# A change to a kernel

A Trainium2 kernel in raw Bass. Each change is traced through the code before it is run; then its result is given, and at the end why.

## The inputs

From the reference program:

~~~python
D_MODEL = 1024
BATCH = 1
SEQ = 512
DEPTH = 2
DEC_BATCH = 8
DEC_SEQ = 1
PAST_LEN = 4096
PAGE_SIZE = 128
D_MIX = 2 * D_MODEL
CONV_WIDTH = 4
CHUNK = 64
NORM_EPS = 1e-6
SSD_WIDTH = D_MIX // 2
SSD_HEAD_DIM = 64
SSD_HEADS = SSD_WIDTH // SSD_HEAD_DIM
SSD_GROUPS = 2
SSD_HPG = SSD_HEADS // SSD_GROUPS
SSD_STATE = 128
SSD_CONV_DIM = SSD_WIDTH + 2 * SSD_GROUPS * SSD_STATE
RET_WIDTH = D_MIX // 4
RET_HEADS = 4
RET_HEAD_DIM = RET_WIDTH // RET_HEADS
ROPE_BASE = 10000.0
LRU_WIDTH = D_MIX // 4
LRU_BLOCKS = 8
LRU_BLOCK_DIM = LRU_WIDTH // LRU_BLOCKS
LRU_C = 8.0
IN_WIDTH = SSD_WIDTH + SSD_CONV_DIM + SSD_HEADS + 4 * RET_WIDTH + 2 * LRU_WIDTH
PEER_KEYS = 128
PEER_EXPERTS = PEER_KEYS * PEER_KEYS
PEER_HEADS = 8
PEER_TOPK = 16
PEER_QUERY_DIM = 256
PEER_HALF = PEER_QUERY_DIM // 2
PEER_TOKEN_BLOCK = 256
kernel_name = 'hymba_ssd_retnet_rglru_peer_step'
~~~

The reference program's inputs, by name, type and shape:

~~~text
x_prompt: float32 [1, 512, 1024]
x_sample: float32 [8, 1, 1024]
state_ssd: float32 [2, 8, 16, 128, 64]
state_ssd_conv: float32 [2, 8, 3, 1536]
state_ret: float32 [2, 8, 4, 128, 128]
state_lru: float32 [2, 8, 512]
state_lru_conv: float32 [2, 8, 3, 512]
norm1_w: float32 [2, 1024]
w_in: float32 [2, 1024, 5648]
ssd_conv_w: float32 [2, 4, 1536]
ssd_conv_b: float32 [2, 1536]
ssd_dt_bias: float32 [2, 16]
ssd_a_log: float32 [2, 16]
ssd_d: float32 [2, 16]
ssd_norm_w: float32 [2, 1024]
lru_conv_w: float32 [2, 4, 512]
lru_conv_b: float32 [2, 512]
lru_wa: float32 [2, 8, 64, 64]
lru_ba: float32 [2, 512]
lru_wi: float32 [2, 8, 64, 64]
lru_bi: float32 [2, 512]
lru_lambda: float32 [2, 512]
w_out: float32 [2, 2048, 1024]
norm2_w: float32 [2, 1024]
peer_wq: float32 [2, 1024, 2048]
peer_keys: float32 [2, 8, 2, 128, 128]
peer_u: float32 [2, 16384, 1024]
peer_v: float32 [2, 16384, 1024]
final_norm_w: float32 [1024]
~~~

## The kernel

This version passes the check below. Parts that the changes do not touch are left out, as marked.

~~~python
from contextlib import ExitStack
import numpy as np
import concourse.bass as bass
from concourse import mybir
F32 = mybir.dt.float32
U32 = mybir.dt.uint32
ACT = mybir.ActivationFunctionType
ALU = mybir.AluOpType
AX = mybir.AxisListType
DEPTH, D, SEQ, NS = 2, 1024, 512, 8
T = SEQ + NS
HALF = T // 2
PAST = 4096
EPS = 1e-6
KT = D // 128
H_SSD, P_SSD, N_SSD = 16, 64, 128
H_RET, D_RET = 4, 128
KEYS, H_PEER, TOPK = 128, 8, 16
HC = 2 * H_PEER
SLOTS = H_PEER * TOPK
CH = 128
NCH = SEQ // CH
XBC, XR, KV, Q, Z, G, GATE = 0, 12, 16, 24, 28, 36, 40
NT = 44
Y_SSD, Y_RET, MIX = 16, 24, 28
UNITS = NT + 16 + 16
RING = 4
TILES_L = 1 + NT + 8 + 16
TT = T // 5
NB, BT = 13, T // 13
QUADS = BT // 4
GRP = 4
NG = KEYS // GRP
EARLY = NG // 2
TILE_PAIR = 2 * (BT // 4)
AB = BT
C_N1, C_N2, C_CW, C_CB, C_D, C_NW, C_BA, C_BI, C_LAM, NCOL = 0, 8, 16, 80, 96, 104, 112, 116, 120, 124
K_COS, K_SIN, K_PERM, K_ID, K_MASK, K_DM, K_GAM, K_TE, K_IOTA, K_ONE, K_FW, NCST = np.cumsum(
    [0, T, T, 128, 128, 128, 4 * CH, 4 * CH, 4, 128, 128, 8]).tolist()
CHEAD = 16
GAMMA_CH = [float((1.0 - 2.0 ** (-5 - h)) ** CH) for h in range(H_RET)]
GAMMA = [float(1.0 - 2.0 ** (-5 - h)) for h in range(H_RET)]
SCALE = D_RET ** -0.5
def decoder_step(nc, x, w, wdt, keys, u_tab, v_tab, cols, heads, cbuf, h0, wblk, s_ssd, s_ret, cst, gates, early,
                 y, o_ssd_p, o_ret_p, o_tail, o_cbuf, o_lru, o_ssd_s, o_ret_s):
    with ExitStack() as ctx:
        def sb(name, shape):
            return ctx.enter_context(nc.sbuf_tensor(name, shape, F32))
        def sem(name):
            return ctx.enter_context(nc.semaphore(name))
        xT = sb("xT", [128, KT, T])
        hT = sb("hT", [128, KT, T])
        ring = sb("ring", [128, RING, 8, 128])
        C = sb("C", [128, NCST])
        col = sb("col", [128, NCOL])
        head = sb("head", [H_SSD, 2])
        cb = sb("cb", [128, 16, 3, NS])
        cbn = sb("cbn", [128, 16, 3, NS])
# ... lines 59 to 64 left out
        c8 = sb("c8", [128, 6, 4])
        nA = sb("nA", [H_SSD, 1])
        PN = NT * T
        AN = PN + 11312
        AR = sb("AR", [128, AN])
        P = AR[:, 0:PN].rearrange("p (i t) -> p i t", t=T)
        top = [PN]
        def take(shape):
            n = int(np.prod(shape))
            ap = AR[:, top[0]:top[0] + n]
            top[0] += n
            assert top[0] <= AN, (top[0], AN)
            if len(shape) == 2:
                ap = ap.rearrange("p (a b) -> p a b", b=shape[1])
            if len(shape) == 3:
                ap = ap.rearrange("p (a b c) -> p a b c", b=shape[1], c=shape[2])
            return ap
# ... lines 82 to 87 left out
        sc = take((2, CH))
        mr = take((H_RET, CH))
        dec = take((2, 4, CH))
# ... lines 91 to 93 left out
        crow = take((4, CH))
        S = take((H_SSD, P_SSD))
# ... lines 96 to 103 left out
        RW = H_SSD * P_SSD + H_SSD + H_RET * D_RET
        tk_s = take((RW,))
        rm_s = take((RW,))
        st_s_t = [take((H_SSD, P_SSD)) for _ in range(2)]
        sr_s_t = [take((H_RET, D_RET)) for _ in range(2)]
        ab_s = take((H_SSD,))
        sdt = take((H_SSD,))
        rows_kept = take((4, T))
        R_CUM, R_NCUM, R_DT, R_TE = range(4)
        def row(i):
            return (rows_kept[0:H_SSD, i, :] if i < 4 else rows_tmp[0:H_SSD, i - 4, :])
# ... lines 115 to 117 left out
        U = [take((8, GRP * 128)) for _ in range(2)]
        gh = take((2, T))
        gijT = take((3, T))
        PEER = top[0]
# ... lines 122 to 141 left out
        V = [take((GRP, D)) for _ in range(2)]
        gt = [take((NB, GRP * BT)) for _ in range(2)]
        W = [take((GRP, T)) for _ in range(2)]
        ga = [take((GRP, T)) for _ in range(2)]
        PS = ctx.enter_context(nc.psum_tensor("PS", [128, 8, 512], F32))
        ident, ones = C[:, K_ID:K_ID + 128], C[:, K_ONE:K_ONE + 128]
        iota = C[:, K_IOTA:K_IOTA + 128]
        def halves(bank):
            return PS[:, bank:bank + 2, 0:HALF]
        def two(ap):
            return ap.rearrange("p (h t) -> p h t", h=2)
        def hs(i):
            return slice(i * HALF, (i + 1) * HALF)
        ld_x, ld_small, ld_keys = sem("ld_x"), sem("ld_small"), sem("ld_keys")
# ... lines 156 to 166 left out
        ck_s, ck_sc, ck_mr = sem("ck_s"), sem("ck_sc"), sem("ck_mr")
        ck_seg, ck_exp, ck_m = sem("ck_seg"), sem("ck_exp"), sem("ck_m")
        ck_y, ck_yr, ck_ye = sem("ck_y"), sem("ck_yr"), sem("ck_ye")
        ck_st, ck_S, st_p = sem("ck_st"), sem("ck_S"), sem("st_p")
        s_t, s_tk = sem("s_t"), sem("s_tk")
        s_rm, s_bc, s_new = sem("s_rm"), sem("s_bc"), sem("s_new")
        s_y, s_ye = sem("s_y"), sem("s_ye")
        ld_s, st_s = [sem("ld_s0"), sem("ld_s1")], [sem("st_s0"), sem("st_s1")]
        yn_y, yn_sq, yn_ss, yn_rt, yn_m = (sem(f"yn_{n}") for n in ("y", "sq", "ss", "rt", "m"))
        lr_p, lr_a, lr_t = sem("lr_p"), sem("lr_a"), sem("lr_t")
        lr_q, lr_r, lr_h = sem("lr_q"), sem("lr_r"), sem("lr_h")
# ... lines 178 to 191 left out
        def apart(eng):
            eng.sem_inc(passed, 1)
        class Order:
            def __init__(self, eng, s):
                self.eng, self.s, self.n, self.settled = eng, s, 0, 0
            def restart(self):
                assert self.settled == self.n
                apart(self.eng)
                self.eng.sem_clear(self.s)
                self.n = self.settled = 0
            def mark(self, ins):
                ins.then_inc(self.s, 1)
                self.n += 1
            def settle(self):
                self.eng.wait_ge(self.s, self.n)
                self.settled = self.n
            def then(self, ins):
                self.mark(ins)
                self.settle()
        H0, W0, Y0, GE0, ACC0, G0 = 2 * GRP, 2 * GRP, 2 * KT, 2, KT, AB // 4
        block = ctx.enter_context(nc.Block())
        @block.sync
        def _(sp):
            sp.dma_start(C[:, :], cst).then_inc(ld_x, 16)
            sp.dma_start(xT[:, :, :], x).then_inc(ld_x, 16)
            for s, n in ((w_free, RING), (pj_free, 2), (m_h, H0), (m_w, W0), (m_y, Y0), (m_gelu, GE0), (m_acc, ACC0),
                         (g_mm, G0), (g_cp, 2)):
                sp.sem_inc(s, n)
# ... lines 220 to 222 left out
            with sp.Fori(0, DEPTH) as l:
                def load_unit(g, s):
                    sp.dma_start(ring[:, s, :, :], w[l, g * RING + s]).then_inc(ld_w[s], 16)
# ... lines 226 to 243 left out
                def load_u(j, n, b):
                    sp.wait_ge(m_h, n * GRP + H0 - GRP)
                    sp.dma_start(U[b], u_tab[l, j]).then_inc(ld_u[b], 16)
                def load_gates_v(j, n, b):
                    sp.wait_ge(m_w, n * GRP + W0 - GRP)
                    sp.dma_start(gt[b], gates[:, :, bass.ds(j * GRP * BT, GRP * BT)].rearrange("n p c -> p n c")).then_inc(ld_g[b], 16)
                    sp.wait_ge(m_y, n * KT + Y0 - KT)
                    sp.dma_start(V[b], v_tab[l, j]).then_inc(ld_v[b], 16)
# ... lines 252 to 273 left out
                with sp.Fori(0, EARLY // 2) as i:
                    for b in range(2):
# ... lines 276 to 278 left out
                        load_gates_v(i * 2 + b, n, b)
            sp.wait_ge(n_h, KT * (2 * DEPTH + 1))
            sp.dma_start(y, hT[:, :, :]).then_inc(st_y, 16)
            sp.wait_ge(st_y, 16)
        @block.gpsimd
        def _(pool):
            with pool.Fori(0, DEPTH) as l:
                pool.wait_ge(m_acc, l * NG * KT + ACC0)
                apart(pool)
                for dst, src in ((col[:, :], cols[l]), (head[:, :], heads[l]), (cb[:, :, :, :], cbuf[l]),
                                 (lru0[:, :, :], h0[l]), (blk[:, :, :], wblk[l]), (wd[:, :, :], wdt[l])):
                    pool.dma_start(dst, src).then_inc(ld_small, 16)
                pool.wait_ge(act_x, 16 * l + 16 + 1)
                pool.wait_ge(rot_x, 8 * l + 8 + 1)
                pool.wait_ge(dt_r, l + 1)
                apart(pool)
                with pool.Fori(0, NS // 2) as i:
                    for b in range(2):
                        pool.wait_ge(st_s[b], 32 * (l * (NS // 2) + i) + 1)
                        apart(pool)
                        pool.dma_start(st_s_t[b], s_ssd[l, i * 2 + b]).then_inc(ld_s[b], 16)
                        pool.dma_start(sr_s_t[b], s_ret[l, i * 2 + b]).then_inc(ld_s[b], 16)
                pool.wait_ge(ck_0, l + 1)
                apart(pool)
                with pool.Fori(0, NCH) as c:
                    pool.wait_ge(ck_S, 7 * (l * NCH + c) + 1)
                    rows = hT[0:H_SSD, 0:4, 0:SEQ].rearrange("p i (c j) -> p i c j", j=CH)
                    pool.tensor_copy(crow[0:H_SSD, :, :], rows[:, :, c, :]).then_inc(ck_x, 1)
                pool.wait_ge(ck_S, 7 * NCH * (l + 1) + 1)
                apart(pool)
                pool.dma_start(o_ssd_p[l], S.rearrange("p a b -> p (a b)")).then_inc(st_p, 16)
                pool.dma_start(o_ret_p[l], Sr.rearrange("p a b -> p (a b)")).then_inc(st_p, 16)
                pool.wait_ge(st_p, 32 * l + 32)
                pool.sem_inc(states_out, 1)
                pool.wait_ge(lr_h, 3 * l + 3)
                apart(pool)
                pool.dma_start(o_tail[l], tail[:, :, :]).then_inc(st_small, 16)
                pool.dma_start(o_cbuf[l], cbn[:, :, :, :]).then_inc(st_small, 16)
                pool.dma_start(o_lru[l], lruo[:, :, :]).then_inc(st_small, 16)
                pool.wait_ge(x_mid, KT * l + KT)
                apart(pool)
                pool.dma_start(kT, keys[l]).then_inc(ld_keys, 16)
                pool.wait_ge(st_small, 48 * l + 48)
                pool.sem_inc(small_out, 1)
                pool.wait_ge(q_in, HC * l + HC)
                apart(pool)
                with pool.Fori(1, 5) as t:
                    pool.wait_ge(q_s, l * 5 + t + 1)
                    pool.tensor_copy(qs, qT.rearrange("p h (t c) -> p h t c", c=TT)[:, :, t, :]).then_inc(q_cp, 1)
            pool.wait_ge(st_p, 32 * DEPTH)
            pool.wait_ge(st_small, 48 * DEPTH)
        @block.tensor
        def _(pe):
            mm = pe.matmul
            def sums(src, bank, done, base):
                for k in range(KT):
                    pe.wait_ge(done, base + k + 1)
                    for h in range(2):
                        last = mm(PS[:, bank + h, 0:HALF], ones, src[:, k, hs(h)], start=(k == 0), stop=(k == KT - 1))
                return last
            def unit(l, g, s, b, k0, k1, src, first=True, final=True):
                pe.wait_ge(ld_w[s], (l * (UNITS // RING) + g) * 16 + 16)
                for h in range(2):
                    for k in range(8):
                        last = mm(PS[:, 2 * b + h, 0:HALF], ring[:, s, k, :], src[:, k0 + k, hs(h)],
                                  start=(first and k == 0), stop=(final and k == 7), skip_group_check=True)
                return last
            pe.wait_ge(ld_x, 32)
            with pe.Fori(0, DEPTH) as l:
# ... lines 348 to 356 left out
                def project(g, s):
                    pe.wait_ge(pj_free, tile0 + g * RING + s + 2)
                    unit(l, g, s, s % 2, 0, 8, hT).then_inc(pj, 1)
# ... lines 360 to 381 left out
                with pe.Fori(0, NS // RING) as i:
                    for s in range(RING):
                        n = l * NS + i * RING + s
                        b = s % 2
                        pe.wait_ge(s_rm, n + 1)
                        pe.wait_ge(s_new, n + 1)
                        pe.wait_ge(s_ye, n + 1)
                        one = C[0:NS, K_ONE:K_ONE + 128]
                        mm(PS[:, 7, 0:H_SSD], one, rm_s[0:NS, D:D + H_SSD], start=True, stop=True)
                        for g in range(2):
                            mm(PS[:, 4 + g, :], one, rm_s[0:NS, g * 512:(g + 1) * 512], start=True, stop=True)
                        mm(PS[:, 6, :], one, rm_s[0:NS, D + H_SSD:RW], start=True, stop=True).then_inc(s_bc, 1)
                        project(i + 8, s)
                        pe.wait_ge(s_new, n + 1 + 1)
                        cur = bass.ds(i * RING + s + SEQ, 1)
                        for j in range(8):
                            mm(PS[:, 7, H_SSD + j:H_SSD + j + 1], st_s_t[b][:, 2 * j:2 * j + 2, :], P[:, XBC + 10 + j // 4, cur],
                               start=True, stop=True, skip_group_check=True)
                        for h in range(H_RET):
                            last = mm(PS[:, 7, H_SSD + 8 + h:H_SSD + 9 + h], sr_s_t[b][:, h, :], P[:, Q + h, cur],
                                      start=True, stop=True, skip_group_check=True)
                        last.then_inc(s_y, 1)
                for s in range(RING):
                    project(10, s)
                pe.wait_ge(pj_free, tile0 + 1 + NT + 2)
                pe.wait_ge(s_ye, NS * (l + 1) + 1)
                apart(pe)
                with pe.Fori(0, NCH) as c:
# ... lines 410 to 426 left out
                    for h in range(H_RET):
                        last = mm(PS[:, 6, h * CH:(h + 1) * CH], xc[:, 12 + h, :], xc[:, 20 + h, :], start=True, stop=True)
                    last.then_inc(ck_s, 1)
                    def decays(q):
                        if q == 0:
# ... lines 432 to 436 left out
                        else:
                            pe.wait_ge(ck_exp, 8 * it + 2 * (q - 1))
                        seg, cum = 7 - q % 2, 2 + q % 2
                        mm(PS[:, seg, :], ident, C[:, K_MASK:K_MASK + CH].unsqueeze(1).to_broadcast([128, 4, CH]),
                           start=True, stop=False, skip_group_check=True)
                        for r in range(4):
                            h = 4 * q + r
                            pick = C[0:H_SSD, K_ID + h:K_ID + h + 1].to_broadcast([H_SSD, CH])
                            o = slice(r * CH, (r + 1) * CH)
                            mm(PS[:, seg, o], pick, crow[0:H_SSD, 0, :], start=False, stop=False, skip_group_check=True)
                            mm(PS[:, seg, o], crow[0:H_SSD, 1, :], pick, start=False, stop=(r == 3), skip_group_check=True)
                            last = mm(PS[:, cum, o], pick, crow[0:H_SSD, 0, :], start=True, stop=True)
                        last.then_inc(ck_seg, 1)
                    def outputs(q):
                        pe.wait_ge(ck_m, 12 * it + 3 * q + 3 + 1)
                        if q == 0:
                            pe.wait_ge(ck_tok, 4 * it + 3)
                        for r in range(4):
                            h = 4 * q + r
                            p0 = 64 * (h % 2)
                            o = PS[p0:p0 + 64, h // 8, (h // 2 % 4) * CH:(h // 2 % 4 + 1) * CH]
                            mm(o, vdt[:, h, :], dec[:, q % 2, r, :], start=True, stop=False, skip_group_check=True)
                            last = mm(o, S[:, h, :], ec[:, q % 2, r, :], start=False, stop=True, skip_group_check=True)
                        last.then_inc(ck_y, 1)
# ... lines 461 to 474 left out
                    last.then_inc(ck_yr, 1)
                    pe.wait_ge(ck_sc, it + 1)
                    pe.wait_ge(ck_exp, 8 * it + 8)
                    for g in range(2):
# ... lines 479 to 516 left out
                def scores(n, transposed):
                    pe.wait_ge(q_cp, n + 1)
                    pe.wait_ge(q_sc, n + 1)
                    pe.wait_ge(q_tr, transposed + 1)
                    for j in range(HC):
                        last = mm(PS[0:TT, 4 + j // 4, (j % 4) * KEYS:(j % 4 + 1) * KEYS], qs[:, j, :], kT[:, j, :], start=True, stop=True)
                    last.then_inc(q_s, 1)
                def product(n, b, e):
                    pe.wait_ge(m_gelu, n * GRP + e + GE0 - 1)
                    for h in range(2):
                        for k in range(KT):
                            last = mm(PS[:, 2 * (e % 2) + h, 0:HALF], U[b][:, k, e * 128:(e + 1) * 128],
                                      hT[:, k, hs(h)], start=(k == 0), stop=(k == KT - 1))
                    last.then_inc(m_h, 1)
                def products(n, b, loads):
                    pe.wait_ge(ld_u[b], 16 * loads)
                    for e in range(GRP):
                        product(n, b, e)
                def choice(t, more):
                    n = l * 5 + t
                    if more:
                        scores(n + 1, n)
                    for b in range(2):
                        products(l * NG + t * 2 + b, b, l * (NG // 2) + t + 1)
                    pe.wait_ge(q_g, n + 1 + 1)
                    if more:
                        pe.wait_ge(q_sc, n + 2 + 1)
                    for j in range(3):
                        last = pe.transpose(PS[:, 4, j * TT:(j + 1) * TT], gij[0:TT, j, :], C[0:TT, K_ID:K_ID + TT])
                    last.then_inc(q_tp, 1)
# ... lines 547 to 552 left out
                def gate_quad(n, q):
                    pe.wait_ge(g_cp, n + q + 1)
                    pe.wait_ge(g_ab, (n + q) * 8 + 8)
                    for r in range(4):
                        s = (4 * q + r) % AB
                        last = mm(PS[:, 5 + q % 2, r * KEYS:(r + 1) * KEYS], Bh[:, s, :], Ah[:, s, :], start=True, stop=True)
                    last.then_inc(g_mm, 1)
# ... lines 560 to 569 left out
                def results(n, b, loads):
                    pe.wait_ge(ld_v[b], 16 * loads)
                    pe.wait_ge(m_w, n * GRP + GRP + W0)
                    for d in range(KT):
                        pe.wait_ge(m_acc, n * KT + d + ACC0 - 1)
                        for h in range(2):
                            for e in range(GRP):
                                last = mm(PS[:, 4 + 2 * (d % 2) + h, 0:HALF], V[b][:, e, d * 128:(d + 1) * 128],
                                          W[b][:, e, hs(h)], start=(e == 0), stop=(e == GRP - 1))
                        last.then_inc(m_y, 1)
                u0, v0, ld0 = l * NG + EARLY, l * NG, l * (NG // 2)
                LATE = NG - EARLY
# ... lines 582 to 593 left out
        def _(act):
            A = act.activation
            own = Order(act, a_seq)
            def norm(m, ready, base):
                for k in range(KT):
                    act.wait_ge(ready, base + k + 1)
                    A(hT[:, k, :], xT[:, k, :], ACT.Square).then_inc(n_sq, 1)
                act.wait_ge(n_ss, m + 1)
                A(two(rs), halves(0), ACT.Sqrt, bias=eps[:, 0:1], scale=1.0 / D).then_inc(n_rt, 1)
            act.wait_ge(ld_x, 32)
            act.wait_ge(dt_q, 1)
            with act.Fori(0, DEPTH) as l:
# ... lines 606 to 608 left out
                act.wait_ge(pj, tile0 + 1)
                A(two(dtr[0:H_SSD, :]), PS[0:H_SSD, 6:8, 0:HALF], ACT.Copy).then_inc(dt_raw, 1)
                def take_tile(g, s, func, done):
                    act.wait_ge(pj, tile0 + g * RING + s + 2)
                    own.then(A(two(P[:, g * RING + s, :]), halves(2 * (s % 2)), func))
                    act.sem_inc(pj_free, 1)
                    act.sem_inc(w_free, 1)
                    act.sem_inc(done, 1)
                def activate(g, s, func):
                    act.wait_ge(conv, 16 * l + g * RING + s + 1)
                    A(P[:, g * RING + s, :], cv[:, s % 2, :], func).then_inc(act_x, 1)
                def group_loop(a, b, func, done, post=None, post_func=None):
                    with act.Fori(a, b) as g:
                        own.restart()
                        for s in range(RING):
                            take_tile(g, s, func, done)
                            if post is not None:
                                activate(g - post, s, post_func)
# ... lines 627 to 638 left out
                with act.Fori(0, NS // RING) as i:
                    own.restart()
                    for s in range(RING):
                        n = l * NS + i * RING + s
                        b = s % 2
                        take_tile(i + 8, s, ACT.Silu, mixin)
                        act.wait_ge(s_y, n + 1)
                        act.dma_start(o_ssd_s[l, i * RING + s], st_s_t[b].rearrange("p a b -> p (a b)")).then_inc(st_s[b], 16)
                        act.dma_start(o_ret_s[l, i * RING + s], sr_s_t[b].rearrange("p a b -> p (a b)")).then_inc(st_s[b], 16)
                        A(P[:, Y_SSD:Y_SSD + 12, bass.ds(i * RING + s + SEQ, 1)], PS[:, 7, H_SSD:H_SSD + 12].unsqueeze(2), ACT.Copy).then_inc(s_ye, 1)
                group_loop(10, 11, ACT.Gelu, mixin)
                act.wait_ge(ck_0, l + 1)
                act.wait_ge(act_x, 16 * l + 16 + 1)
                apart(act)
                with act.Fori(0, NCH) as c:
                    it = l * NCH + c
                    Pc = P[:, :, 0:SEQ].rearrange("p i (c j) -> p i c j", j=CH)
                    act.wait_ge(ck_S, 7 * it + 1)
                    A(xc[:, 0:12, :], Pc[:, XBC:XBC + 12, c, :], ACT.Copy).then_inc(ck_x, 1)
                    act.wait_ge(ck_t, it + 1)
                    act.wait_ge(ck_st, it + 1)
                    A(btok.rearrange("p a b -> p (a b)"), PS[:, 2, 0:2 * CH], ACT.Copy).then_inc(ck_atok, 1)
                    A(vtok.rearrange("p a b -> p (a b)"), PS[:, 4, :], ACT.Copy).then_inc(ck_atok, 1)
                    act.wait_ge(ck_s, it + 1)
                    act.wait_ge(ck_m, 12 * it + 1)
                    A(sc.rearrange("p a b -> p (a b)"), PS[:, 5, 0:2 * CH], ACT.Copy).then_inc(ck_sc, 1)
                    for q in range(4):
                        act.wait_ge(ck_seg, 4 * it + q + 1)
                        if q >= 2:
                            act.wait_ge(ck_y, 4 * it + q - 1)
                            act.wait_ge(ck_m, 12 * it + 3 * (q - 1) + 1)
                        A(dec[:, q % 2, :, :].rearrange("p a b -> p (a b)"), PS[:, 7 - q % 2, :], ACT.Exp).then_inc(ck_exp, 1)
                        A(ec[:, q % 2, :, :].rearrange("p a b -> p (a b)"), PS[:, 2 + q % 2, :], ACT.Exp).then_inc(ck_exp, 1)
                    act.wait_ge(ck_y, 4 * it + 4)
                    A(Pc[:, Y_SSD:Y_SSD + 8, c, :], PS[:, 0:2, :].rearrange("p b (i j) -> p (b i) j", j=CH), ACT.Copy).then_inc(ck_ye, 1)
                    act.wait_ge(ck_yr, it + 1)
                    A(Pc[:, Y_RET:Y_RET + 4, c, :], PS[:, 4, :].rearrange("p (i j) -> p i j", j=CH), ACT.Copy).then_inc(ck_ye, 1)
                for n in range(8):
                    i, j = n // 2, n % 2
# ... lines 678 to 680 left out
                act.wait_ge(ck_ye, 2 * NCH * (l + 1) + 1)
                act.wait_ge(s_ye, NS * (l + 1) + 1)
                A(P[:, 8:12, :], P[:, Y_RET:Y_RET + 4, :], ACT.Square).then_inc(yn_sq, 1)
                for k in range(8):
                    act.wait_ge(yn_y, 8 * l + k + 1)
                    A(P[:, k, :], P[:, Y_SSD + k, :], ACT.Square).then_inc(yn_sq, 1)
                act.wait_ge(yn_ss, 2 * l + 1)
                A(rr[:, :, 0:SEQ], PS[:, 0:4, :], ACT.Sqrt, bias=eps[:, 0:1], scale=1.0 / D_RET).then_inc(yn_rt, 1)
                A(rr[:, :, SEQ:T], PS[:, 6, 0:4 * NS].rearrange("p (h s) -> p h s", s=NS), ACT.Sqrt,
                  bias=eps[:, 0:1], scale=1.0 / D_RET).then_inc(yn_rt, 1)
                act.wait_ge(yn_ss, 2 * l + 2)
                A(two(rs), halves(4), ACT.Sqrt, bias=eps[:, 0:1], scale=1.0 / D).then_inc(yn_rt, 1)
# ... lines 693 to 696 left out
                act.wait_ge(lr_q, l + 1)
                A(lt, lt, ACT.Sqrt).then_inc(lr_r, 1)
                norm(2 * l + 1, x_mid, KT * l)
                for b in range(2):
                    act.wait_ge(st_s[b], 32 * (NS // 2) * (l + 1) + 1)
                apart(act)
                with act.Fori(0, 4) as g:
                    own.restart()
# ... lines 705 to 710 left out
                def early_gelu(j, e):
                    n = l * NG + j
                    act.wait_ge(m_h, n * GRP + e + 1 + H0)
                    act.wait_ge(a_out[e % 2], 16 * (2 * (l * EARLY + j) + e // 2) + 1)
                    A(two(gh[:, e % 2, :]), halves(2 * (e % 2)), ACT.Gelu).then_inc(m_gelu, 1)
                def take_scores(n):
                    act.wait_ge(q_s, n + 1 + 1)
                    A(s_sb[0:TT, :, :].rearrange("p a b -> p (a b)"), PS[0:TT, 4:8, :].rearrange("p a b -> p (a b)"), ACT.Copy).then_inc(q_sc, 1)
                def choice(t, more):
                    n = l * 5 + t
# ... lines 721 to 732 left out
                    o = gijT[:, :, 4 * TT:T] if not more else gijT.rearrange("p a (t c) -> p a t c", c=TT)[:, :, t, :]
                    A(o, PS[:, 4, 0:3 * TT].rearrange("p (a c) -> p a c", a=3), ACT.Copy).then_inc(q_tr, 1)
                act.wait_ge(q_in, HC * (l + 1))
                A(qs, qT[:, :, 0:TT], ACT.Copy).then_inc(q_cp, 1)
# ... lines 737 to 740 left out
                def gate_quad(n, q, b):
                    act.wait_ge(g_mm, n + q + 1 + G0)
                    o = 4 * (q % QUADS)
                    A(stage[b][:, :, o:o + 4].rearrange("p k t -> p t k"),
                      PS[:, 5 + q % 2, :].rearrange("p (t k) -> p t k", k=KEYS), ACT.Copy).then_inc(g_cp, 1)
                def store_gates(n, blk_i, b):
                    act.wait_ge(g_cp, n + 2)
                    act.dma_start(gates[blk_i], stage[b].rearrange("p k t -> p (k t)")).then_inc(g_out[b], 16)
# ... lines 749 to 774 left out
                        act.wait_ge(m_w, (l * NG + i) * GRP + e + W0 - 1)
                        A(two(gh[:, e % 2, :]), halves(2 * (e % 2)), ACT.Gelu).then_inc(m_gelu, 1)
            norm(2 * DEPTH, m_acc, DEPTH * NG * KT + ACC0 - KT)
            for b in range(2):
                act.wait_ge(st_s[b], 32 * DEPTH * (NS // 2) + 1)
        @block.vector
        def _(dve):
            own = Order(dve, v_seq)
            ts, tt, stt = dve.tensor_scalar, dve.tensor_tensor, dve.scalar_tensor_tensor
            def norm(m, w_col):
                dve.wait_ge(n_rt, m + 1)
                own.then(dve.reciprocal(rs, rs))
                for k in range(KT):
                    stt(hT[:, k, :], xT[:, k, :], w_col[:, k:k + 1], rs, ALU.mult, ALU.mult).then_inc(n_h, 1)
            def log1p_of(e, s, w, acc):
                own.then(ts(s, e, 2.0, None, ALU.add))
                own.then(dve.reciprocal(s, s))
                own.then(tt(s, e, s, ALU.mult))
                own.then(tt(w, s, s, ALU.mult))
                own.then(ts(acc, w, 1.0 / 17, None, ALU.mult))
                for k in (15, 13, 11, 9, 7, 5, 3):
                    own.then(stt(acc, acc, 1.0 / k, w, ALU.add, ALU.mult))
                own.then(stt(acc, acc, 1.0, s, ALU.add, ALU.mult))
            dve.memset(eps[:, :], EPS).then_inc(dt_q, 1)
            dve.wait_ge(ld_x, 32)
            with dve.Fori(0, DEPTH) as l:
                own.restart()
                tile0 = l * TILES_L
                dve.wait_ge(ld_small, 96 * l + 96)
# ... lines 804 to 858 left out
                with dve.Fori(0, 4) as i:
                    own.restart()
                    for j, t0 in enumerate((KV, Q)):
                        X = P[:, t0 + i, :]
# ... lines 863 to 870 left out
                own.then(ts(tk_s[0:NS, D + H_SSD:RW], PS[0:NS, 6, :], SCALE, None, ALU.mult))
                own.then(tt(tk_s[0:NS, 0:D].rearrange("p (h q) -> p h q", q=P_SSD), PS[0:NS, 4:6, :].rearrange("p b (h q) -> p (b h) q", q=P_SSD),
                            sdt[0:NS, :].unsqueeze(2).to_broadcast([NS, H_SSD, P_SSD]), ALU.mult))
                with dve.Fori(0, NS // 2) as i:
                    for b in range(2):
                        own.restart()
                        n = l * NS + i * 2 + b
                        cur = bass.ds(i * 2 + b + SEQ, 1)
                        s, r = st_s_t[b], sr_s_t[b]
                        dve.wait_ge(s_bc, n + 1)
                        ts(rm_s[0:NS, :], tk_s[0:NS, :], C[0:NS, bass.ds(i * 2 + b + K_ID, 1)], None, ALU.mult).then_inc(s_rm, 1)
                        dve.wait_ge(ld_s[b], 32 * (l * (NS // 2) + i + 1))
                        for h in range(H_RET):
                            own.mark(ts(r[:, h, :], r[:, h, :], GAMMA[h], None, ALU.mult))
                        dve.wait_ge(s_bc, n + 1 + 1)
                        own.then(dve.tensor_copy(ab_s, PS[:, 7, 0:H_SSD]))
                        own.then(tt(s, s, ab_s.unsqueeze(2).to_broadcast([128, H_SSD, P_SSD]), ALU.mult))
# ... lines 888 to 894 left out
                own.restart()
                dve.wait_ge(pj, tile0 + 1 + NT)
                own.then(dve.tensor_copy(hT[0:H_SSD, 0:4, 0:SEQ], rows_kept[0:H_SSD, :, 0:SEQ]))
                for b in range(2):
                    dve.wait_ge(st_s[b], 32 * (NS // 2) * (l + 1) + 1)
                    apart(dve)
                dve.wait_ge(states_out, l + 1)
                own.mark(dve.memset(S, 0.0))
# ... lines 903 to 906 left out
                with dve.Fori(0, NCH) as c:
# ... lines 908 to 910 left out
                    X = PS[:, 0:2, :].rearrange("p b (h q) -> p (b h) q", q=P_SSD)
# ... lines 912 to 915 left out
                    dve.sem_inc(ck_tok, 1)
                    tt(vdt, X, bc(tok[:, 0, :], P_SSD), ALU.mult).then_inc(ck_tok, 1)
                    tt(vend, X, bc(tok[:, 1, :], P_SSD), ALU.mult).then_inc(ck_tok, 1)
                    tt(kend, PS[:, 3, :].rearrange("p (h j) -> p h j", j=CH), bc(C[:, K_TE:K_TE + 4], CH), ALU.mult).then_inc(ck_tok, 1)
                    dve.wait_ge(ck_s, it + 1)
                    tt(mr, PS[:, 6, :].rearrange("p (h j) -> p h j", j=CH), C[:, K_DM:K_DM + 4 * CH].rearrange("p (h j) -> p h j", j=CH),
                       ALU.mult).then_inc(ck_mr, 1)
                    tt(xc[:, 20:24, :], xc[:, 20:24, :], C[:, K_GAM:K_GAM + 4 * CH].rearrange("p (h j) -> p h j", j=CH),
                       ALU.mult).then_inc(ck_mr, 1)
                    dve.wait_ge(ck_sc, it + 1)
                    for q in range(4):
                        g = q // 2
                        dve.wait_ge(ck_exp, 8 * it + 2 * q + 2)
                        dve.tensor_copy(cd[:, 4 * q:4 * q + 4].unsqueeze(2), ec[:, q % 2, :, CH - 1:CH]).then_inc(ck_m, 1)
                        dve.wait_ge(ck_m, 12 * it + 3 * q + 1 + 1)
                        tt(dec[:, q % 2, :, :], dec[:, q % 2, :, :], sc[:, g:g + 1, :].to_broadcast([128, 4, CH]), ALU.mult).then_inc(ck_m, 1)
                        tt(ec[:, q % 2, :, :], ec[:, q % 2, :, :], xc[:, 10 + g:11 + g, :].to_broadcast([128, 4, CH]), ALU.mult).then_inc(ck_m, 1)
                    dve.wait_ge(ck_st, it + 1 + 1)
                    own.then(tt(S, S, bc(cd, P_SSD), ALU.mult))
                    for g in range(2):
                        tt(S[:, 8 * g:8 * g + 8, :], S[:, 8 * g:8 * g + 8, :],
                           PS[:, (5, 2)[g], :].rearrange("p (h q) -> p h q", q=P_SSD), ALU.add).then_inc(ck_S, 1)
                    for h in range(H_RET):
                        stt(Sr[:, h, :], Sr[:, h, :], GAMMA_CH[h], PS[:, 3, h * CH:(h + 1) * CH], ALU.mult, ALU.add).then_inc(ck_S, 1)
                    dve.wait_ge(ck_S, 7 * it + 6 + 1)
                    dve.sem_inc(ck_S, 1)
                own.restart()
                dve.wait_ge(s_ye, NS * (l + 1) + 1)
                dve.wait_ge(ck_ye, 2 * NCH * (l + 1) + 1)
                dve.wait_ge(mixin, 16 * (l + 1))
# ... lines 946 to 955 left out
                for i in range(8):
                    stt(P[:, Z + i, :], P[:, Y_SSD + i, :], col[:, C_NW + i:C_NW + i + 1], rs, ALU.mult, ALU.mult).then_inc(yn_m, 1)
                flat = lambda ap: ap.rearrange("p a b -> p (a b)")
                dve.wait_ge(lr_t, 8 * l + 8)
# ... lines 960 to 977 left out
                with dve.Fori(0, 2) as g:
                    own.restart()
                    for m in range(RING):
                        dve.wait_ge(pj, tile0 + NT + 1 + g * RING + m + 1)
                        X = two(xT[:, g * RING + m, :])
# ... lines 983 to 987 left out
                with dve.Fori(0, 5) as t:
                    own.restart()
                    n = l * 5 + t
                    R = slice(0, TT)
# ... lines 992 to 1042 left out
                def gating(n, b, loads, early_loads=None):
                    dve.wait_ge(ld_g[b], 16 * loads)
                    if early_loads is not None:
                        dve.wait_ge(ld_a[b], 16 * early_loads)
                    dve.wait_ge(m_y, n * KT + Y0 - KT)
                    for e in range(GRP):
                        if early_loads is None:
                            dve.wait_ge(m_gelu, (n + EARLY) * GRP + e + 1 + GE0)
                        g = gh[:, e % 2, :] if early_loads is None else ga[b][:, e, :]
                        tt(W[b][:, e, :].rearrange("p (n c) -> p n c", c=BT), g.rearrange("p (n c) -> p n c", c=BT),
                           gt[b][:, :, e * BT:(e + 1) * BT], ALU.mult).then_inc(m_w, 1)
                def adding(n):
                    for d in range(KT):
                        dve.wait_ge(m_y, n * KT + d + 1 + Y0)
                        X = two(xT[:, d, :])
                        tt(X, X, halves(4 + 2 * (d % 2)), ALU.add).then_inc(m_acc, 1)
                n0, ld0 = l * NG, l * (NG // 2)
                LATE = NG - EARLY
# ... lines 1061 to 1077 left out
def kernel(**inputs):
# ... lines 1079 to 1081 left out
    def feat(a):
        return a.reshape(DEPTH, -1, 128).transpose(0, 2, 1)
# ... lines 1084 to 1118 left out
    ang = np.tile((inv[:, None] * pos[None, :]).astype(np.float32), (2, 1)).astype(np.float64)
    perm = np.zeros((128, 128))
    perm[np.arange(64) + 64, np.arange(64)] = -1.0
    perm[np.arange(64), np.arange(64) + 64] = 1.0
    j, k = np.arange(CH)[:, None], np.arange(CH)[None, :]
    mask = np.where(k >= j, 0.0, -1e30)
    lg = np.log(1.0 - 2.0 ** (-5.0 - np.arange(H_RET)))
    dm = np.stack([np.where(k >= j, np.exp((k - j) * g), 0.0) * SCALE for g in lg], axis=1).reshape(128, -1)
    gam = np.tile(np.concatenate([np.exp((np.arange(CH) + 1) * g) for g in lg])[None], (128, 1))
    te = np.stack([np.exp((CH - 1 - np.arange(CH)) * g) * SCALE for g in lg], axis=1)
    cst = np.concatenate([np.cos(ang), np.sin(ang), perm, np.eye(128), mask, dm, gam, te,
                          np.tile(np.arange(128.0)[None], (128, 1)), np.ones((128, 128))], axis=1).astype(np.float32)
# ... lines 1131 to 1136 left out
    args = {n: nc.dram_tensor(n, a.shape, F32, kind="ExternalInput").ap() for n, a in ins.items()}
    args["gates"] = nc.dram_tensor("gates", (NB, 128, KEYS * BT), F32, kind="Internal").ap()
    args["early"] = nc.dram_tensor("early", (EARLY, 128, GRP * T), F32, kind="Internal").ap()
    args |= {n: nc.dram_tensor(n, s, F32, kind="ExternalOutput").ap() for n, s in outs.items()}
# ... lines 1141 to 1154 left out
~~~

## The check

Each version is built for the chip and then run in the instruction-level simulator with its race detector on. The run must end, and the outputs must be finite and agree with the reference within bounds. A version can fail by a data race, a semaphore race, a deadlock, NaN or inf, wrong values, a read of memory that it has not written, or a refusal by the build. The simulator fills memory that was never written with NaN and refuses most reads of bytes that still belong to an earlier tile. The race detector takes semaphore waits and drains, with what follows from them, as order. Queue order serves between TensorE's matmuls and transposes, except in the row-tile case below; on another engine it does not order a compute instruction's write after an earlier compute instruction's read, whatever the distance. It also counts as data races, when nothing orders them, two engines on one PSUM bank and 32-partition quadrant, reads included; two matmuls from different row tiles of one tiling mode into one bank and quadrant; and two Pool instructions in which different Q7 cores both read or both write the same 16 partitions, the cores being counted from each operand's start partition. A wait on an engine's compute instruction covers its earlier compute instructions. Most reads of SBUF or PSUM bytes last written under another tensor's name are refused, padding included.

## Change 1, to the kernel above

~~~diff
--- before.py
+++ after.py
@@ -65,7 +65,7 @@
         c8 = sb("c8", [128, 6, 4])
         nA = sb("nA", [H_SSD, 1])
         PN = NT * T
-        AN = PN + 11312
+        AN = PN + 11360
         AR = sb("AR", [128, AN])
         P = AR[:, 0:PN].rearrange("p (i t) -> p i t", t=T)
         top = [PN]
@@ -104,8 +104,8 @@
         RW = H_SSD * P_SSD + H_SSD + H_RET * D_RET
         tk_s = take((RW,))
         rm_s = take((RW,))
-        st_s_t = [take((H_SSD, P_SSD)) for _ in range(2)]
-        sr_s_t = [take((H_RET, D_RET)) for _ in range(2)]
+        st_s_t = [take((H_SSD, P_SSD)) for _ in range(RING)]
+        sr_s_t = [take((H_RET, D_RET)) for _ in range(RING)]
         ab_s = take((H_SSD,))
         sdt = take((H_SSD,))
         rows_kept = take((4, T))
@@ -171,7 +171,7 @@
         s_t, s_tk = sem("s_t"), sem("s_tk")
         s_rm, s_bc, s_new = sem("s_rm"), sem("s_bc"), sem("s_new")
         s_y, s_ye = sem("s_y"), sem("s_ye")
-        ld_s, st_s = [sem("ld_s0"), sem("ld_s1")], [sem("st_s0"), sem("st_s1")]
+        ld_s, st_s = ([sem(f"{n}_s{i}") for i in range(RING)] for n in ("ld", "st"))
         yn_y, yn_sq, yn_ss, yn_rt, yn_m = (sem(f"yn_{n}") for n in ("y", "sq", "ss", "rt", "m"))
         lr_p, lr_a, lr_t = sem("lr_p"), sem("lr_a"), sem("lr_t")
         lr_q, lr_r, lr_h = sem("lr_q"), sem("lr_r"), sem("lr_h")
@@ -212,8 +212,8 @@
         block = ctx.enter_context(nc.Block())
         @block.sync
         def _(sp):
+            sp.dma_start(xT[:, :, :], x).then_inc(ld_x, 16)
             sp.dma_start(C[:, :], cst).then_inc(ld_x, 16)
-            sp.dma_start(xT[:, :, :], x).then_inc(ld_x, 16)
             for s, n in ((w_free, RING), (pj_free, 2), (m_h, H0), (m_w, W0), (m_y, Y0), (m_gelu, GE0), (m_acc, ACC0),
                          (g_mm, G0), (g_cp, 2)):
                 sp.sem_inc(s, n)
@@ -292,12 +292,12 @@
                 pool.wait_ge(rot_x, 8 * l + 8 + 1)
                 pool.wait_ge(dt_r, l + 1)
                 apart(pool)
-                with pool.Fori(0, NS // 2) as i:
-                    for b in range(2):
-                        pool.wait_ge(st_s[b], 32 * (l * (NS // 2) + i) + 1)
+                with pool.Fori(0, NS // RING) as i:
+                    for b in range(RING):
+                        pool.wait_ge(st_s[b], 32 * (l * (NS // RING) + i) + 1)
                         apart(pool)
-                        pool.dma_start(st_s_t[b], s_ssd[l, i * 2 + b]).then_inc(ld_s[b], 16)
-                        pool.dma_start(sr_s_t[b], s_ret[l, i * 2 + b]).then_inc(ld_s[b], 16)
+                        pool.dma_start(st_s_t[b], s_ssd[l, i * RING + b]).then_inc(ld_s[b], 16)
+                        pool.dma_start(sr_s_t[b], s_ret[l, i * RING + b]).then_inc(ld_s[b], 16)
                 pool.wait_ge(ck_0, l + 1)
                 apart(pool)
                 with pool.Fori(0, NCH) as c:
@@ -382,23 +382,22 @@
                 with pe.Fori(0, NS // RING) as i:
                     for s in range(RING):
                         n = l * NS + i * RING + s
-                        b = s % 2
                         pe.wait_ge(s_rm, n + 1)
                         pe.wait_ge(s_new, n + 1)
-                        pe.wait_ge(s_ye, n + 1)
                         one = C[0:NS, K_ONE:K_ONE + 128]
-                        mm(PS[:, 7, 0:H_SSD], one, rm_s[0:NS, D:D + H_SSD], start=True, stop=True)
                         for g in range(2):
                             mm(PS[:, 4 + g, :], one, rm_s[0:NS, g * 512:(g + 1) * 512], start=True, stop=True)
-                        mm(PS[:, 6, :], one, rm_s[0:NS, D + H_SSD:RW], start=True, stop=True).then_inc(s_bc, 1)
+                        mm(PS[:, 6, :], one, rm_s[0:NS, D + H_SSD:RW], start=True, stop=True)
+                        pe.wait_ge(s_ye, n + 1)
+                        mm(PS[:, 7, 0:H_SSD], one, rm_s[0:NS, D:D + H_SSD], start=True, stop=True).then_inc(s_bc, 1)
                         project(i + 8, s)
                         pe.wait_ge(s_new, n + 1 + 1)
                         cur = bass.ds(i * RING + s + SEQ, 1)
                         for j in range(8):
-                            mm(PS[:, 7, H_SSD + j:H_SSD + j + 1], st_s_t[b][:, 2 * j:2 * j + 2, :], P[:, XBC + 10 + j // 4, cur],
+                            mm(PS[:, 7, H_SSD + j:H_SSD + j + 1], st_s_t[s][:, 2 * j:2 * j + 2, :], P[:, XBC + 10 + j // 4, cur],
                                start=True, stop=True, skip_group_check=True)
                         for h in range(H_RET):
-                            last = mm(PS[:, 7, H_SSD + 8 + h:H_SSD + 9 + h], sr_s_t[b][:, h, :], P[:, Q + h, cur],
+                            last = mm(PS[:, 7, H_SSD + 8 + h:H_SSD + 9 + h], sr_s_t[s][:, h, :], P[:, Q + h, cur],
                                       start=True, stop=True, skip_group_check=True)
                         last.then_inc(s_y, 1)
                 for s in range(RING):
@@ -437,14 +436,12 @@
                         else:
                             pe.wait_ge(ck_exp, 8 * it + 2 * (q - 1))
                         seg, cum = 7 - q % 2, 2 + q % 2
-                        mm(PS[:, seg, :], ident, C[:, K_MASK:K_MASK + CH].unsqueeze(1).to_broadcast([128, 4, CH]),
-                           start=True, stop=False, skip_group_check=True)
                         for r in range(4):
                             h = 4 * q + r
                             pick = C[0:H_SSD, K_ID + h:K_ID + h + 1].to_broadcast([H_SSD, CH])
                             o = slice(r * CH, (r + 1) * CH)
-                            mm(PS[:, seg, o], pick, crow[0:H_SSD, 0, :], start=False, stop=False, skip_group_check=True)
-                            mm(PS[:, seg, o], crow[0:H_SSD, 1, :], pick, start=False, stop=(r == 3), skip_group_check=True)
+                            mm(PS[:, seg, o], pick, crow[0:H_SSD, 0, :], start=True, stop=False, skip_group_check=True)
+                            mm(PS[:, seg, o], crow[0:H_SSD, 1, :], pick, start=False, stop=True, skip_group_check=True)
                             last = mm(PS[:, cum, o], pick, crow[0:H_SSD, 0, :], start=True, stop=True)
                         last.then_inc(ck_seg, 1)
                     def outputs(q):
@@ -640,12 +637,11 @@
                     own.restart()
                     for s in range(RING):
                         n = l * NS + i * RING + s
-                        b = s % 2
                         take_tile(i + 8, s, ACT.Silu, mixin)
                         act.wait_ge(s_y, n + 1)
-                        act.dma_start(o_ssd_s[l, i * RING + s], st_s_t[b].rearrange("p a b -> p (a b)")).then_inc(st_s[b], 16)
-                        act.dma_start(o_ret_s[l, i * RING + s], sr_s_t[b].rearrange("p a b -> p (a b)")).then_inc(st_s[b], 16)
                         A(P[:, Y_SSD:Y_SSD + 12, bass.ds(i * RING + s + SEQ, 1)], PS[:, 7, H_SSD:H_SSD + 12].unsqueeze(2), ACT.Copy).then_inc(s_ye, 1)
+                        act.dma_start(o_ssd_s[l, i * RING + s], st_s_t[s].rearrange("p a b -> p (a b)")).then_inc(st_s[s], 16)
+                        act.dma_start(o_ret_s[l, i * RING + s], sr_s_t[s].rearrange("p a b -> p (a b)")).then_inc(st_s[s], 16)
                 group_loop(10, 11, ACT.Gelu, mixin)
                 act.wait_ge(ck_0, l + 1)
                 act.wait_ge(act_x, 16 * l + 16 + 1)
@@ -659,9 +655,6 @@
                     act.wait_ge(ck_st, it + 1)
                     A(btok.rearrange("p a b -> p (a b)"), PS[:, 2, 0:2 * CH], ACT.Copy).then_inc(ck_atok, 1)
                     A(vtok.rearrange("p a b -> p (a b)"), PS[:, 4, :], ACT.Copy).then_inc(ck_atok, 1)
-                    act.wait_ge(ck_s, it + 1)
-                    act.wait_ge(ck_m, 12 * it + 1)
-                    A(sc.rearrange("p a b -> p (a b)"), PS[:, 5, 0:2 * CH], ACT.Copy).then_inc(ck_sc, 1)
                     for q in range(4):
                         act.wait_ge(ck_seg, 4 * it + q + 1)
                         if q >= 2:
@@ -697,8 +690,8 @@
                 act.wait_ge(lr_q, l + 1)
                 A(lt, lt, ACT.Sqrt).then_inc(lr_r, 1)
                 norm(2 * l + 1, x_mid, KT * l)
-                for b in range(2):
-                    act.wait_ge(st_s[b], 32 * (NS // 2) * (l + 1) + 1)
+                for b in range(RING):
+                    act.wait_ge(st_s[b], 32 * (NS // RING) * (l + 1) + 1)
                 apart(act)
                 with act.Fori(0, 4) as g:
                     own.restart()
@@ -775,8 +768,8 @@
                         act.wait_ge(m_w, (l * NG + i) * GRP + e + W0 - 1)
                         A(two(gh[:, e % 2, :]), halves(2 * (e % 2)), ACT.Gelu).then_inc(m_gelu, 1)
             norm(2 * DEPTH, m_acc, DEPTH * NG * KT + ACC0 - KT)
-            for b in range(2):
-                act.wait_ge(st_s[b], 32 * DEPTH * (NS // 2) + 1)
+            for b in range(RING):
+                act.wait_ge(st_s[b], 32 * DEPTH * (NS // RING) + 1)
         @block.vector
         def _(dve):
             own = Order(dve, v_seq)
@@ -871,15 +864,15 @@
                 own.then(ts(tk_s[0:NS, D + H_SSD:RW], PS[0:NS, 6, :], SCALE, None, ALU.mult))
                 own.then(tt(tk_s[0:NS, 0:D].rearrange("p (h q) -> p h q", q=P_SSD), PS[0:NS, 4:6, :].rearrange("p b (h q) -> p (b h) q", q=P_SSD),
                             sdt[0:NS, :].unsqueeze(2).to_broadcast([NS, H_SSD, P_SSD]), ALU.mult))
-                with dve.Fori(0, NS // 2) as i:
-                    for b in range(2):
+                with dve.Fori(0, NS // RING) as i:
+                    for b in range(RING):
                         own.restart()
-                        n = l * NS + i * 2 + b
-                        cur = bass.ds(i * 2 + b + SEQ, 1)
+                        n = l * NS + i * RING + b
+                        cur = bass.ds(i * RING + b + SEQ, 1)
                         s, r = st_s_t[b], sr_s_t[b]
                         dve.wait_ge(s_bc, n + 1)
-                        ts(rm_s[0:NS, :], tk_s[0:NS, :], C[0:NS, bass.ds(i * 2 + b + K_ID, 1)], None, ALU.mult).then_inc(s_rm, 1)
-                        dve.wait_ge(ld_s[b], 32 * (l * (NS // 2) + i + 1))
+                        ts(rm_s[0:NS, :], tk_s[0:NS, :], C[0:NS, bass.ds(i * RING + b + K_ID, 1)], None, ALU.mult).then_inc(s_rm, 1)
+                        dve.wait_ge(ld_s[b], 32 * (l * (NS // RING) + i + 1))
                         for h in range(H_RET):
                             own.mark(ts(r[:, h, :], r[:, h, :], GAMMA[h], None, ALU.mult))
                         dve.wait_ge(s_bc, n + 1 + 1)
@@ -895,8 +888,8 @@
                 own.restart()
                 dve.wait_ge(pj, tile0 + 1 + NT)
                 own.then(dve.tensor_copy(hT[0:H_SSD, 0:4, 0:SEQ], rows_kept[0:H_SSD, :, 0:SEQ]))
-                for b in range(2):
-                    dve.wait_ge(st_s[b], 32 * (NS // 2) * (l + 1) + 1)
+                for b in range(RING):
+                    dve.wait_ge(st_s[b], 32 * (NS // RING) * (l + 1) + 1)
                     apart(dve)
                 dve.wait_ge(states_out, l + 1)
                 own.mark(dve.memset(S, 0.0))
@@ -918,6 +911,8 @@
                     tt(vend, X, bc(tok[:, 1, :], P_SSD), ALU.mult).then_inc(ck_tok, 1)
                     tt(kend, PS[:, 3, :].rearrange("p (h j) -> p h j", j=CH), bc(C[:, K_TE:K_TE + 4], CH), ALU.mult).then_inc(ck_tok, 1)
                     dve.wait_ge(ck_s, it + 1)
+                    tt(sc, PS[:, 5, 0:2 * CH].rearrange("p (a b) -> p a b", b=CH),
+                       C[:, K_MASK:K_MASK + CH].unsqueeze(1).to_broadcast([128, 2, CH]), ALU.mult).then_inc(ck_sc, 1)
                     tt(mr, PS[:, 6, :].rearrange("p (h j) -> p h j", j=CH), C[:, K_DM:K_DM + 4 * CH].rearrange("p (h j) -> p h j", j=CH),
                        ALU.mult).then_inc(ck_mr, 1)
                     tt(xc[:, 20:24, :], xc[:, 20:24, :], C[:, K_GAM:K_GAM + 4 * CH].rearrange("p (h j) -> p h j", j=CH),
@@ -928,7 +923,7 @@
                         dve.wait_ge(ck_exp, 8 * it + 2 * q + 2)
                         dve.tensor_copy(cd[:, 4 * q:4 * q + 4].unsqueeze(2), ec[:, q % 2, :, CH - 1:CH]).then_inc(ck_m, 1)
                         dve.wait_ge(ck_m, 12 * it + 3 * q + 1 + 1)
-                        tt(dec[:, q % 2, :, :], dec[:, q % 2, :, :], sc[:, g:g + 1, :].to_broadcast([128, 4, CH]), ALU.mult).then_inc(ck_m, 1)
+                        stt(dec[:, q % 2, :, :], dec[:, q % 2, :, :], 1.0, sc[:, g:g + 1, :].to_broadcast([128, 4, CH]), ALU.min, ALU.mult).then_inc(ck_m, 1)
                         tt(ec[:, q % 2, :, :], ec[:, q % 2, :, :], xc[:, 10 + g:11 + g, :].to_broadcast([128, 4, CH]), ALU.mult).then_inc(ck_m, 1)
                     dve.wait_ge(ck_st, it + 1 + 1)
                     own.then(tt(S, S, bc(cd, P_SSD), ALU.mult))
@@ -1121,7 +1116,7 @@
     perm[np.arange(64) + 64, np.arange(64)] = -1.0
     perm[np.arange(64), np.arange(64) + 64] = 1.0
     j, k = np.arange(CH)[:, None], np.arange(CH)[None, :]
-    mask = np.where(k >= j, 0.0, -1e30)
+    mask = np.where(k >= j, 1.0, 0.0)
     lg = np.log(1.0 - 2.0 ** (-5.0 - np.arange(H_RET)))
     dm = np.stack([np.where(k >= j, np.exp((k - j) * g), 0.0) * SCALE for g in lg], axis=1).reshape(128, -1)
     gam = np.tile(np.concatenate([np.exp((np.arange(CH) + 1) * g) for g in lg])[None], (128, 1))
~~~

### Trace

1. Hunks in order.
 - `AN` grows by 48 floats per partition. `st_s_t` and `sr_s_t` go from 2 to `RING` = 4 buffers each, and `ld_s` and `st_s` from 2 to 4 semaphores each.
 - SP: the loads of `C` and `xT` swap places; both add to `ld_x`.
 - Pool state loop: 2 trips of 4 instead of 4 of 2.
 - PE step loop: the banks 4, 5 and 6 broadcasts move ahead of the `s_ye` wait; bank 7 goes last and carries `s_bc`; buffer index `b` becomes `s`.
 - `decays`: the mask matmul goes; each 128-column piece now starts with `start=True`.
 - ACT steps: the bank 7 copy moves ahead of the two stores. ACT chunks: the `sc` copy goes, with its waits on `ck_s` and `ck_m`. Final `st_s` waits are resized.
 - DVE: state loop resized; `sc` is now a masked multiply out of bank 5; `dec` is clamped by `ALU.min` with 1.0 before the multiply.
 - Host: the mask becomes 1/0.

2. Space. The step buffers are `tk_s` and `rm_s` (2 × 1552 = 3104), `st_s_t` 4096, `sr_s_t` 2048, `ab_s` and `sdt` 32: 9280 floats. With `rows_kept` at 4 × 520 = 2080 this is 11360, exactly the new constant. Old steps need 6208, and 6208 + 2080 = 8288 is under 11312, so another family overlaid on this region set the old peak. The printed `sc`, `S`, `crow` and others cannot fit beside the steps in 11312, which supports an overlay. The rewinding lines are left out, but the sum matches and `AR` grows only 192 bytes.

3. Does the wider step region hit live overlaid bytes? Before loading, Pool waits `act_x` 16l+17, `rot_x` 8l+9 and `dt_r` l+1, the ends of convolution, rotation and decay-row work. Afterwards DVE waits `st_s[b]` for every `b` before `memset(S, 0.0)`; ACT waits `ck_0` before it writes `xc`, and Pool waits it before `crow`. The `ck_0` increment lies in lines left out. Later ACT again waits all four `st_s` before `apart(act)`. The guards cover all four buffers, not just the old two.

4. `st_s` counts. Each buffer is stored twice a layer, 32 each time. Pool at l=0, i=0 needs 1; at i=1 needs 33; at l=1, i=0 needs 65; at l=1, i=1 needs 97. DVE's layer end needs 64(l+1)+1 = 65, then 129; ACT's final wait is 32·2·2+1 = 129. All agree with a starting value of 1. Who gives that 1 to `st_s[2]` and `st_s[3]`? The priming lines are left out; a loop over the list primes four as it did two. No printed line names only two.

5. `ld_s`: both loads give 32. DVE waits 32(2l+i+1): 32, 64, 96, 128. Since the second pair for a slot is issued only after the store wait, and that follows DVE's use, only the full count can satisfy each wait. The Trainium skill's DMA page says that only the full increment means all data landed; 32 is the full sum of both DMAs.

6. PE step order. Are banks 4–6 safe before `s_ye`? Their reader is DVE. At n=0 `s_rm` comes after the `own.then` reads of banks 4–6 into `tk_s`. At n=3 and n=7, `s_new` n+1 closes the previous step's DVE reads. ACT's tile copies in this loop use `halves(2 * (s % 2))`, banks 0–3. Bank 7, which ACT reads, stays behind `s_ye` n+1. DVE waits `s_bc` n+2 before reading; the increment is now on the last of the four matmuls, and matmuls complete in order, so it covers banks 4–6 and the `rm_s` reads.

7. Could that order hang? Step n's `s_ye` wait needs ACT's copy for n−1, which needs `s_y` of n−1, already issued. ACT's `take_tile` needs `project(i + 8, s)`, which PE issues before `s_y`. No circle.

8. Stores after the ACT copy: ACT still waits `s_y` n+1, which follows PE's wait on `s_new` n+2 and its own state reads, so the DMA reads finished states. Anything that used `s_ye` to mean "stored" would be hit, but reuse of the buffers goes through `st_s`.

9. `ld_x`: printed users wait for 32, so load order is immaterial.

10. `decays` without the mask. For each r, `start=True` writes piece r, then `start=False` adds. `start=True` clears bits of the whole bank, as the Trainium skill's PSUM page states, but not data; pieces 0..r−1 are complete and are never added to again. The second matmul finds its own bits set. The cumulative bank is a different one. Sums are right: row j, column k holds cum_k − cum_j.

11. Unmasked Exp. For k<j the exponent is positive and can be large, possibly past 88, giving inf in `dec`. Does it become NaN? `stt(..., 1.0, ..., ALU.min, ALU.mult)` clamps to 1 first, then multiplies by `sc`, which is exactly 0 there. For k≥j the factor is at most about 1, so the clamp costs rounding only. PE reads `dec` only behind `ck_m` 12it+3q+4, after the multiply. Whether inf actually arises depends on inputs not printed, and it would stand only in scratch.

12. The mask orientation: the old `ident` matmul placed C[j, k]; the new multiply uses C[j, k] on the bank 5 scores, in the layout multiplied into `dec` before. The operands are [128, 2, 128] throughout, with one PSUM input. Legal.

13. `sc` hazards. The write follows DVE's `ck_s` wait; reads follow `dve.wait_ge(ck_sc, it + 1)`. Write after the prior chunk's read, same engine: `own.then(tt(S, S, ...))` waits on a later DVE instruction, which covers the `dec` multiplies. PE's rewrite of bank 5 waits `ck_sc`, now set by the actual reader. One incrementer, 1 per chunk: values 1..8.

14. What did the removed ACT waits also order? The first `dec` and `ec` writes of a chunk: `act.wait_ge(ck_S, 7 * it + 1)` covers DVE's previous chunk, and the earlier `ck_y` 4it+4 wait covers PE's reads. `ck_sc` also used to imply that ACT had read banks 2 and 4. The state matmuls additionally wait `ck_exp` 8it+8, later on ACT. The q=0 guard for bank 2 is in lines left out; `ck_atok` exists for that reader.

15. Weighing: nothing printed fails. The riskiest new access is the unmasked Exp, closed by the `ALU.min` clamp ahead of the zeroed `sc`; next is priming of the two new `st_s`, unseen. The forecast is a pass, with leftover doubt on inf in scratch and on hidden guards.

Verdict before the run: it passes the check (chance of passing: 70 in 100).

### Result

The version produced NaN or inf.

~~~text
NonfiniteError: dt.float32@PS_set+3584:[[4096, 128], [1, 512]]_acted has 2368 nonfinite elements, 3.61328125%
~~~

## Trying a fix

`PS` holds 4096 floats per partition, so `PS_set+3584` is 7·512, the start of bank 7, and the 512 columns are the whole bank. The instruction is ACT's `Exp` from `PS[:, 7 - q % 2, :]` into `dec`, for an even `q`; 2368 of its 65536 results are nonfinite. Change 1 drops the mask matmul from `decays`, so entries with k<j hold cum_k − cum_j > 0, and past about 88 fp32 `Exp` overflows. Step 11 foresaw inf but judged it harmless: the `ALU.min` clamp runs on DVE afterwards, while the check refuses the activation itself. The exponent must be bounded before `Exp`. ACT can do so while it reads the bank, with `Relu` of the negated sum, so neither the mask matmul nor another engine's access is needed. The same line serves bank 6 for odd `q`.

~~~diff
--- before.py
+++ after.py
@@ -650,4 +650,5 @@
                     it = l * NCH + c
                     Pc = P[:, :, 0:SEQ].rearrange("p i (c j) -> p i c j", j=CH)
+                    own.restart()
                     act.wait_ge(ck_S, 7 * it + 1)
                     A(xc[:, 0:12, :], Pc[:, XBC:XBC + 12, c, :], ACT.Copy).then_inc(ck_x, 1)
@@ -661,5 +662,7 @@
                             act.wait_ge(ck_y, 4 * it + q - 1)
                             act.wait_ge(ck_m, 12 * it + 3 * (q - 1) + 1)
-                        A(dec[:, q % 2, :, :].rearrange("p a b -> p (a b)"), PS[:, 7 - q % 2, :], ACT.Exp).then_inc(ck_exp, 1)
+                        seg = dec[:, q % 2, :, :].rearrange("p a b -> p (a b)")
+                        own.then(A(seg, PS[:, 7 - q % 2, :], ACT.Relu, scale=-1.0))
+                        A(seg, seg, ACT.Exp, scale=-1.0).then_inc(ck_exp, 1)
                         A(ec[:, q % 2, :, :].rearrange("p a b -> p (a b)"), PS[:, 2 + q % 2, :], ACT.Exp).then_inc(ck_exp, 1)
                     act.wait_ge(ck_y, 4 * it + 4)
~~~

`Exp` now sees −relu(−x) = min(x, 0), so `dec` is at most about 1, and exponents for k≥j are unchanged. `own.then` orders the in-place read after the `Relu` write; `own.restart()` clears `a_seq` each chunk, so its waits count 1 to 4 every trip. `ck_exp` still gains two per `q`. The remaining risk is a hidden bank guard that relied on ACT setting `ck_sc`, or an overlay conflict later; a pass is more likely. Chance of passing: 77 in 100.

The patched version passed the check.

The run confirms that bounding the exponent before `Exp` removes the nonfinite result; the patched version was not run on a chip. The patch removes the inf that the check refuses and keeps the mask matmul out. It costs one more ACT instruction and wait per `q`, and an `own.restart()` per chunk. The `ALU.min` clamp on `dec` is now redundant, since `Exp` sees no positive input. That the left-out bank guards hold is supported by this run alone.

## Why change 1 failed

The rule comes from the check: "NaN or inf" fails a version, and the message applies this to an activation's own result, before any output is compared. Before the change, the −1e30 that the mask matmul put into the bank for k<j kept `Exp` at 0 there.

On a chip, by the arithmetic, min(inf, 1) = 1 times an `sc` of 0 gives 0, so likely only the checker objects (not run).

The trace in hindsight. Step 11 went wrong. It reached the place and the threshold, "possibly past 88, giving inf in `dec`", then dismissed it with "it would stand only in scratch". It assumed that only outputs must be finite, although the check lists "NaN or inf" among its failures without limiting it to outputs. Step 15 repeated this by calling the Exp "closed by the `ALU.min` clamp". The clamp stands behind `dve.wait_ge(ck_exp, 8 * it + 2 * q + 2)`, so it cannot keep the Exp's result finite.

A printed sign was there: the new clamp at 1.0 serves only values above 1, which the unmasked half produces. The input values are not printed, but the sums run over 128 positions.

The doubt about priming the new `st_s` names no fault: the patched version keeps the four buffers and passes. The sums of step 2 and the counts of steps 4 and 5 hold.

To carry over. When a mask moves from before an Exp to after it, see that no unmasked exponent can overflow fp32 in the Exp, and bound it before the Exp where it can; under this check an inf there fails even if a later min and a zero factor would remove it.
